# A change to a kernel

A Trainium2 kernel in raw Bass. Each change is traced through the code before it is run; then its result is given, and at the end why.

## The inputs

From the reference program:

~~~python
D_MODEL = 1024
BATCH = 1
SEQ = 128
DEPTH = 2
DEC_BATCH = 1
DEC_SEQ = 256
PAST_LEN = 128
GRID_W = 64
N_EVEN = (DEPTH + 1) // 2
N_ODD = DEPTH // 2
N_MOD = 6
EPS = 1e-6
SSD_HEADDIM = 64
SSD_HEADS = D_MODEL // SSD_HEADDIM
D_SSD = SSD_HEADS * SSD_HEADDIM
SSD_GROUPS = 4
SSD_STATE = 128
SSD_CHUNK = 128
CONV_W = 5
CONV_CH = D_SSD + 2 * SSD_GROUPS * SSD_STATE
D_SGU = D_MODEL
SGU_GROUPS = 4
SGU_GDIM = D_SGU // SGU_GROUPS
SGU_CHUNK = 128
IN_COLS = D_SSD + CONV_CH + 2 * SSD_HEADS + 2 * D_SGU
MLA_HEADS = 8
Q_RANK = 384
KV_RANK = 256
QK_NOPE = 128
QK_ROPE = 64
V_HEAD = 128
QK_DIM = QK_NOPE + QK_ROPE
ROPE_AXIS = QK_ROPE // 2
ROPE_THETA = 10000.0
Q_BLOCK = 128
D_FF = 2816
N_EXPERTS = 8
TOP_K = 2
MOE_BLOCK = 128
kernel_name = 'hybrid_ssd_sgu_mla_dit_step'
~~~

The reference program's inputs, by name, type and shape:

~~~text
x_prompt: float32 [1, 128, 1024]
x_sample: float32 [1, 256, 1024]
c: float32 [1, 1024]
state_ssm: float32 [1, 1, 2, 16, 64, 128]
cache_ckv: float32 [1, 1, 128, 256]
cache_kpe: float32 [1, 1, 128, 64]
c_ctx: float32 [1024]
w_mod: float32 [2, 1024, 6144]
b_mod: float32 [2, 6144]
w_in: float32 [1, 1024, 5152]
conv_w: float32 [1, 5, 2048]
conv_b: float32 [1, 2048]
dt_bias: float32 [1, 2, 16]
a_log: float32 [1, 2, 16]
d_skip: float32 [1, 16]
ssd_norm: float32 [1, 1024]
sgu_norm: float32 [1, 1024]
w_sp: float32 [1, 4, 128, 128]
b_sp: float32 [1, 4, 128]
w_out: float32 [1, 2048, 1024]
ffn_w_gate: float32 [1, 1024, 2816]
ffn_w_up: float32 [1, 1024, 2816]
ffn_w_down: float32 [1, 2816, 1024]
w_dq: float32 [1, 1024, 384]
q_a_norm: float32 [1, 384]
w_uq: float32 [1, 384, 1536]
w_dkv: float32 [1, 1024, 320]
kv_a_norm: float32 [1, 256]
w_ukv: float32 [1, 256, 2048]
q_norm: float32 [1, 192]
k_norm: float32 [1, 192]
w_o: float32 [1, 1024, 1024]
router: float32 [1, 1024, 8]
moe_w_gate: float32 [1, 8, 1024, 2816]
moe_w_up: float32 [1, 8, 1024, 2816]
moe_w_down: float32 [1, 8, 2816, 1024]
~~~

## The kernel

This version passes the check below. Parts that the changes do not touch are left out, as marked.

~~~python
from contextlib import ExitStack
import numpy as np
import concourse.bass as bass
from concourse import mybir
F32 = mybir.dt.float32
I32 = mybir.dt.int32
U32 = mybir.dt.uint32
ACT = mybir.ActivationFunctionType
ALU = mybir.AluOpType
AXX = mybir.AxisListType.X
P = 128
D = 1024
KT = D // P
NT = 3
TOK = NT * P
LAT = 2 * P
EPS = 1e-6
NMOD = 6 * KT
# ... lines 19 to 27 left out
MH, QR, KVR, NOPE, ROPE, VH = 8, 384, 256, 128, 64, 128
QK = NOPE + ROPE
KTILES = 4
# ... lines 31 to 35 left out
RING = 4
SLOT = 4096
BANKS = 8
# ... lines 39 to 50 left out
GU = [(2 * j, 2) for j in range(10)] + [(20, 1), (21, 1)]
GU_LAST = [f0 + n - 1 for f0, n in GU]
# ... lines 53 to 72 left out
def hybrid_trunk(nc, x_prompt, x_sample, c, state_ssm, cache_ckv, cache_kpe, c_ctx, w_mod, b_mod,
# ... lines 74 to 78 left out
    with ctx:
# ... lines 80 to 85 left out
        HTXN = sb("HTXN", [P, 2 * KT * TOK])
# ... lines 87 to 91 left out
        beyond, before = CST[:, 4 * P:5 * P], CST[:, 5 * P:6 * P]
# ... lines 93 to 100 left out
        modT = sb("modT", [P, 2, NMOD, 2])
# ... lines 102 to 106 left out
        bmodc = colT[:, 0, 16:112].rearrange("p (l m) -> p l m", l=2)
# ... lines 108 to 113 left out
        mrow = arena[:, keep_at:keep_at + 1024].rearrange("p (b n) -> p b n", b=2)
# ... lines 115 to 128 left out
        cv_a, raw_a, z_a, u_a, v_a, bt_a, w_a, sgn_r = lay([CCT * CVW, 4 * RAW, NT * D, NT * D, NT * D, NT * 512, 2048, D])
# ... lines 130 to 139 left out
        steps_of = [sgn_r, mrow.rearrange("p b n -> p (b n)")]
# ... lines 141 to 146 left out
        YT = cv_a[:, 0:2 * KT * TOK].rearrange("p (k t) -> p k t", k=2 * KT)
        aT_a, sg_a, tmp_a = lay([FT * TOK, 2 * TOK, 1024])
# ... lines 149 to 151 left out
        (v4_a, kt_a, kp_a, qt_a, qp_a, kq_a, ckvT_a, ckv_a, kpe_a, qaT_a) = lay(
            [KTILES * D, MH * 512, 4 * 512, MH * TOK, 4 * TOK, 2 * MH * QK, 2 * 512, KTILES * KVR, KTILES * ROPE, 3 * TOK])
        VV = v4_a.rearrange("p (k n) -> p k n", k=KTILES)
        kTn = kt_a.rearrange("p (h t) -> p h t", h=MH)
        kTr = kp_a.rearrange("p (h t) -> p h t", h=4)
        qTn = qt_a.rearrange("p (h t) -> p h t", h=MH)
        qTr = qp_a.rearrange("p (h t) -> p h t", h=4)
        kq_v = kq_a.rearrange("p (b n) -> p b n", b=2)
        KQN = kq_v[:, :, 0:D].rearrange("p b (h n) -> p b h n", h=MH)
        KQR = kq_v[:, :, D:].rearrange("p b (h n) -> p b h n", h=MH)
        ckvT = ckvT_a.rearrange("p (k t) -> p k t", k=2)
        ckv = ckv_a.rearrange("p (k n) -> p k n", k=KTILES)
        kpe = kpe_a.rearrange("p (k n) -> p k n", k=KTILES)
        qaT = qaT_a.rearrange("p (k t) -> p k t", k=3)
        xn_a = HTXN[:, KT * TOK:]
        qa = xn_a[:, 0:3 * QR].rearrange("p (t n) -> p t n", t=NT)
# ... lines 168 to 174 stand in the diff
        H2 = XN
        lg_lanes = act_a[:, 0:TOK]
        xe = HTXN[:, 0:NPIECE * KT * P].rearrange("p (i k t) -> p i k t", i=NPIECE, k=KT)
        xrow = XN
# ... lines 179 to 183 left out
        mslot = ([ring_a[:, n * MSLOT:(n + 1) * MSLOT] for n in range(RING * SLOT // MSLOT)]
# ... lines 185 to 232 left out
        ring_full = [sem(f"ring_full{s}") for s in range(RING)]
# ... lines 234 to 243 left out
        xn_ready, x_updated, mod_ready, sv_ready = sems("xn_ready", "x_updated", "mod_ready", "sv_ready")
# ... lines 245 to 251 left out
        mx_ready, pr_ready = sems("mx_ready", "pr_ready")
        ex8_arg, ex8_ready, sel_ready, route_ready = sems("ex8_arg", "ex8_ready", "sel_ready", "route_ready")
        ps_ready, sg5_ready, moe_used = sems("ps_ready", "sg5_ready", "moe_used")
        dest_ready, rows_ready, yrows_ready, order_ready = sems("dest_ready", "rows_ready", "yrows_ready", "order_ready")
        xe_written, y_written = sems("xe_written", "y_written")
        early_loaded, late_loaded = sems("early0", "early1", "early2"), sems("late0", "late1", "late2")
        y_filled, y_whole = sems("y_filled", "y_whole")
# ... lines 259 to 281 stand in the diff
        win = kmaj(w_in[0])
        for j in range(4):
            for first in ((0, 2) if j == 0 else ()):
                mod_chunk(0, first)
            chunk(("xbc", j), (0, win[:, :, D + 512 * j:D + 512 * j + 512]))
            for behind in ((1, 3), (4,), (5,), (6, 7))[j]:
                mod_chunk(0, behind)
        V0 = D + 2048 + 32 + D
        for name, c0 in (("v", V0), ("u", V0 - D), ("z", 0)):
            for j in range(2):
                chunk((name, j), (0, win[:, :, c0 + 512 * j:c0 + 512 * j + 512]))
                if name != "z":
                    mod_chunk(0, MOD_WITH[name] + j)
        for j in range(4):
            chunk(("wout", j), (0, kmaj(w_out[0])[:, :, 256 * j:256 * j + 256]))
        ff_chunks("ffn", ffn_w_gate[0], ffn_w_up[0], ffn_w_down[0])
        chunk("dkv", (0, kmaj(w_dkv[0])))
        chunk("ukv", (0, kmaj(w_ukv[0])))
# ... lines 300 to 311 stand in the diff
        fills, place, turn = [0] * BANKS, {}, [0]
        def filled(label):
            b, n = place[label]
            return bank_full[b], n
        def drained(label):
            b, n = place[label]
            return bank_free[b], n
# ... lines 319 to 324 left out
        for n, label in enumerate(MOE_FILLS):
            MOE_PER[(n + 6) % BANKS] += 1
            MOE_PLACE[label] = ((n + 6) % BANKS, MOE_PER[(n + 6) % BANKS])
        for label, b in ((("y", 0, 0), 2), (("y", 0, 1), 3), (("y", 1, 0), 0), (("y", 1, 1), 1), (("y", 2, 0), 4), (("y", 2, 1), 5),
                         (("T5", 0), 6), (("T5", 1), 7), (("X", 0, 0), 6), (("X", 0, 1), 7)):
# ... lines 330 to 343 left out
        assert PER % MRING == 0
        def moe_landed(label, e):
            n = MOE_CHUNKS.index(label)
            return mslot_full[n % MRING], 16 * (e * (PER // MRING) + n // MRING + 1)
# ... lines 348 to 355 stand in the diff
                 + [("kq", i) for i in range(1, 7)] + [("n", 3)])
        def root_at(label):
            n = ROOTS.index(label)
            return n + 1, stat[:, 8 * n:8 * n + 8]
        const_dram = nc.inline_tensor(consts_np, name="tables").ap()
        iota_dram = nc.inline_tensor(np.tile(np.arange(TOK, dtype=np.float32), (P, 1)), name="slot_numbers").ap()
        x_rows = nc.dram_tensor("expert_rows", [ROWS, D], F32, kind="Internal").ap()
        y_rows = nc.dram_tensor("expert_out", [ROWS, D], F32, kind="Internal").ap()
# ... lines 364 to 367 left out
        def _(pe):
            mm, tp = nc.tensor.matmul, nc.tensor.transpose
            def fill(label, bank=None):
                if bank is None and turn[0] % BANKS == held_bank[0]:
                    turn[0] += 1
                b = turn[0] % BANKS if bank is None else bank
                turn[0] += bank is None
                fills[b] += 1
                place[label] = (b, fills[b])
                if fills[b] > 1:
                    pe.wait_ge(bank_free[b], fills[b] - 1)
                return PSUM[b], bank_full[b]
            def landed(label):
                pe.wait_ge(ring_full[where[label][0]], where[label][1])
            held_bank = [None]
            used = [0]
            def used_amid(label, last):
                used[0] += 1
                last.then_inc(chunk_used, 1)
                released[label] = (chunk_used, used[0])
            def blocks(label, sources):
                bank, full = fill(label)
                for k, src in enumerate(sources):
                    last = tp(bank[:, k * P:(k + 1) * P], src, ident)
                last.then_inc(full, 1)
# ... lines 393 to 395 left out
            bank, full = fill("col")
            tp(bank[:, 0:112], praw[0:112, 0, :], ident[0:112, 0:112])
            tp(bank[:, 112:223], praw[0:111, 1, :], ident[0:111, 0:111]).then_inc(full, 1)
            def to_feature_major(n):
                for t in range(NT):
                    pe.wait_ge(xn_ready, NT * n + t + 1)
                    for half in range(2):
                        blocks(("nt", n, t, half), [XN[:, t, (4 * half + k) * P:(4 * half + k + 1) * P] for k in range(4)])
# ... lines 404 to 407 left out
            def mod_rows(layer, j, at=None):
                label = ("mod", layer, j)
                landed(label)
                w = part(label, KT, 512)
                bank, full = fill(("mr", layer, j), at)
# ... lines 413 to 416 left out
                released[label] = filled(("mr", layer, j))
            def mod_columns(layer, j, at=None):
                pe.wait_ge(*drained(("mr", layer, j)))
                bank, full = fill(("mc", layer, j), at)
                side = MOD_ORDER.index(j) % 2
                for m in range(4):
# ... lines 423 to 436 stand in the diff
                    last = mm(bank[q:q + 32, :], svz[:, k, 30 - 2 * n:62 - 2 * n], w[:, k, :],
                              start=(n == 0 and k < 4), stop=(n == len(group) - 1 and k >= 4))
                if n < len(group) - 1:
# ... lines 440 to 456 stand in the diff
                        for k in range(4):
                            m = which * KT + 4 * half + k
                            last = mm(bank[:, k * P:(k + 1) * P], modT[:, layer, m, s:s + 1].to_broadcast([P, P]), ident, start=True, stop=True)
                        last.then_inc(full, 1)
            def token_major(name, label, lhs, kt, width):
                landed(label)
                w = part(label, kt, width)
                for t in range(NT):
                    bank, full = fill((name, t))
# ... lines 466 to 468 left out
                released[label] = filled((name, NT - 1))
            pe.wait_ge(sv_ready, 1)
            def first_rows(half):
                for t in range(NT):
                    pe.wait_ge(xn_ready, t + 1)
                    blocks(("nt", 0, t, half), [XN[:, t, (4 * half + k) * P:(4 * half + k + 1) * P] for k in range(4)])
# ... lines 475 to 483 left out
            begun = [fill(("xbc", m, "p")) for m in range(4)]
            spare = turn[0] % BANKS
            turn[0] += 1
            def begin(m):
                for k in range(4):
                    mm(begun[m][0][:, 0:TOK], w[:, k, m * P:(m + 1) * P], HT[:, k, :], start=(k == 0), stop=False)
# ... lines 490 to 637 left out
            for t in range(2):
                for half in range(2):
                    pe.wait_ge(*drained(("yu", t, half)))
                bank, full = fill((("wout", 0, "p"), t))
# ... lines 642 to 644 left out
            for t in range(NT):
                pe.wait_ge(yn_ready, t + 1)
                for half in range(2):
                    blocks(("yy", t, half), [Y[:, t, (4 * half + k) * P:(4 * half + k + 1) * P] for k in range(4)])
# ... lines 649 to 658 left out
            bank, full = fill((("wout", 0, "p"), 2))
# ... lines 660 to 662 left out
            released[("wout", 0)] = filled((("wout", 0, "p"), 2))
            for j in range(1, 4):
                token_major(("wout", j, "p"), ("wout", j), YT, 16, 256)
            gate_rows(0, 5, 1)
            to_feature_major(1)
            ht_ready(1)
            for j, (f0, n) in enumerate(GU):
                label = ("ffn", "gu", j)
                landed(label)
                for m in range(n):
                    for name, at in (("g", 0), ("u", 2048)):
                        w = part(label, KT, n * P, at)
                        bank, full = fill((name, f0 + m))
                        for k in range(KT):
# ... lines 677 to 684 stand in the diff
                banks = [fill(("down", dp, t)) for t in range(NT)]
                for fh in range(2):
                    label = ("ffn", "dn", dp, fh)
                    landed(label)
                    w = part(label, FH, 256)
                    for t in range(NT):
                        for f in range(FH):
                            last = mm(banks[t][0][:, 0:256], aT[:, FH * fh + f, t * P:(t + 1) * P], w[:, f, :],
                                      start=(fh == 0 and f == 0), stop=(fh == 1 and f == FH - 1))
                        if fh == 1:
                            last.then_inc(banks[t][1], 1)
                    if fh == 0:
# ... lines 697 to 703 stand in the diff
                blocks(("ckvT", t), [ckv[:, t, k * P:(k + 1) * P] for k in range(2)])
            turn_ckv(3)
            def expand(i):
                kind, t = TILES[i]
                if kind == "k":
                    if i == 0:
                        landed("ukv")
                    pe.wait_ge(*drained(("ckvT", t)))
                    w = part("ukv", 2, 2048)
                    for j in range(4):
                        bank, full = fill(("kv", t, j))
# ... lines 715 to 717 left out
                    released["ukv"] = filled(("kv", t, 3))
                else:
                    pe.wait_ge(*drained(("qaT", t)))
                    for j in range(4):
# ... lines 722 to 724 left out
                        bank, full = fill(("q", t, j))
# ... lines 726 to 728 left out
                        released[("uq", j // 2)] = filled(("q", t, j))
# ... lines 730 to 732 left out
            token_major("dq_p", "dq", HT, KT, QR)
            for t in range(NT):
                pe.wait_ge(ckv_ready, t + 1)
                turn_ckv(t)
            for t in range(NT):
                pe.wait_ge(qa_ready, t + 1)
                blocks(("qaT", t), [qa[:, t, k * P:(k + 1) * P] for k in range(3)])
# ... lines 740 to 779 stand in the diff
                token_major(("wo", j, "p"), ("wo", j), OT, KT, w_)
            gate_rows(1, 5, 3, (0,))
            to_feature_major(3)
            ht_ready(3)
            bank, full = fill("lg_lanes")
            for k in range(KT):
                q = 32 * (k % 4)
                last = mm(bank[q:q + 8, 0:TOK], wrt[:, k, :], HT[:, k, :], start=(k < 4), stop=(k >= 4))
            last.then_inc(full, 1)
            def rows_again(t):
                for half in range(2):
                    blocks(("h2", t, half), [HT[:, 4 * half + k, t * P:(t + 1) * P] for k in range(4)])
            rows_again(0)
            pe.wait_ge(*drained("lg_lanes"))
            bank, full = fill("lg")
# ... lines 795 to 799 left out
            bank, full = fill("rank")
# ... lines 801 to 811 left out
            for q in range(2):
                bank, full = fill(("ga0", q))
# ... lines 814 to 855 left out
            def hidden(e, pieces, kind, j, i):
# ... lines 857 to 861 left out
                if w == 64:
                    parts = [(64 * n, 0, 0, 64, 256 * n, 256) for n in range(2)]
                elif w == 96:
                    parts = ([(32 * n, 0, 32 * n, 32, 0, 384) for n in range(3)]
                             + [(96, P * n, 32 * n, 32, 384, P) for n in range(3)])
                else:
                    parts = [(0, 0, 0, P, 0, 512)]
# ... lines 869 to 885 left out
            def hidden_rest(e, pieces):
                for i in range(NPIECE):
# ... lines 888 to 892 left out
                    if w == 64:
                        parts = [(64 * n, 0, 0, 64, 128 * n, 128) for n in range(2)]
                    elif w == 96:
                        parts = ([(32 * n, 0, 32 * n, 32, 0, 192) for n in range(3)]
                                 + [(96, 64 * n, 32 * n, 32, 192, 64) for n in range(3)])
                    else:
                        parts = [(0, 0, 0, P, 0, 256)]
# ... lines 900 to 967 left out
            def output(e, pieces):
                banks = {}
                for q in range(NDN):
# ... lines 971 to 980 left out
                    for i in (range(len(pieces)) if q == 0 else reversed(range(len(pieces)))):
# ... lines 982 to 985 left out
                        for f in (2 * q, 2 * q + 1):
# ... lines 987 to 991 left out
                            for h in range(2):
# ... lines 993 to 996 left out
                                if f == FT - 1 and w > 64:
                                    last.then_inc(banks[i, h][1], 1)
                            if f == FT - 1 and w == 64:
                                last.then_inc(banks[i, 0][1], 1)
# ... lines 1001 to 1036 left out
            def go_to(e, at, ahead):
# ... lines 1038 to 1043 left out
                for n, v in enumerate(order[:-1]):
                    test = pe.br_eq(variant, v, on_true=body_of(e, v), on_false=f"{at}_not{n + 1}")
                    if n == 0 and ahead is not None:
# ... lines 1047 to 1060 left out
        def _(act):
# ... lines 1062 to 1075 left out
            def evacuate(label, pairs):
                act.wait_ge(*filled(label))
                for out, src in pairs:
                    last = copy(out, src)
                last.then_inc(drained(label)[0], 1)
            def bank_of(label):
                return PSUM[place[label][0]]
            def mod_row(layer, j):
                n = MOD_ORDER.index(j)
# ... lines 1085 to 1094 stand in the diff
                        act.wait_ge(x_updated, NT * (n - 1) + t + 1)
                    square_sum(("n", n), t, X[:, t, :], XN[:, t, :])
            def modulated(n, layer, i, tiles=range(NT), half=0):
                for t in tiles:
# ... lines 1099 to 1101 left out
                    for k in range(4 * half, 4 * half + 4):
                        last = act_fn(HT[:, k, t * P:(t + 1) * P], bank_of(label)[:, (k % 4) * P:(k % 4 + 1) * P], ACT.Identity,
                                      bias=modT[:, layer, i * KT + k, s:s + 1], scale=modT[:, layer, (i + 1) * KT + k, s:s + 1])
                    last.then_inc(drained(label)[0], 1)
            def gates(n, sides=(0, 1)):
                for s in sides:
                    for half in range(2):
                        evacuate(("gb", n, s, half), [(GB[:, s, 512 * half:512 * half + 512], bank_of(("gb", n, s, half))[:, :])])
# ... lines 1110 to 1132 left out
            act.wait_ge(mod_ready, 1)
# ... lines 1134 to 1143 left out
            act.dma_start(wrt[:, :, :], kmaj(router[0])).then_inc(small_loaded, 16)
# ... lines 1145 to 1222 left out
            gates(0)
            act.wait_ge(state_out, 32)
            for t in range(NT):
                for half in range(2):
                    label = ("yu", t, half)
                    evacuate(label, [(YT[:, 8 + 4 * half:12 + 4 * half, t * P:(t + 1) * P], bank_of(label)[:, :].rearrange("p (k t) -> p k t", k=4))])
# ... lines 1229 to 1240 left out
            gates(1)
            modulated(1, 0, 3)
            for f in range(FT):
                act.wait_ge(*filled(("g", f)))
# ... lines 1245 to 1255 stand in the diff
            def expanded(i):
                kind, t = TILES[i]
                if i >= 2:
                    act.wait_ge(*filled(("hT", i - 2, 2)))
                for j in range(4):
                    if kind == "k":
                        b = bank_of(("kv", t, j))[:, :].rearrange("p (h n) -> p h n", h=2)
                        evacuate(("kv", t, j), [(KQN[:, i % 2, 2 * j:2 * j + 2, :], b[:, :, 0:NOPE]),
                                                (VV[:, t, 256 * j:256 * j + 256].rearrange("p (h n) -> p h n", h=2), b[:, :, NOPE:])])
                    else:
                        b = bank_of(("q", t, j))[:, 0:384].rearrange("p (h n) -> p h n", h=2)
                        evacuate(("q", t, j), [(KQN[:, i % 2, 2 * j:2 * j + 2, :], b[:, :, 0:NOPE]),
                                               (KQR[:, i % 2, 2 * j:2 * j + 2, :], b[:, :, NOPE:])])
                if kind == "k":
# ... lines 1270 to 1273 left out
                    copy(KQR[:, i % 2, :, :], kpe[:, t, :].unsqueeze(1).broadcast_to([P, MH, ROPE])).then_inc(kpe_ready, 1)
# ... lines 1275 to 1282 left out
                root(("kq", i), MH)
            def turned(i):
                kind, t = TILES[i]
                n_to, r_to = (kTn, kTr) if kind == "k" else (qTn, qTr)
# ... lines 1287 to 1295 left out
            for t in range(NT):
                evacuate(("dkv_p", t), [(ckv[:, t, :], bank_of(("dkv_p", t))[:, 0:KVR]), (kpe[:, t, :], bank_of(("dkv_p", t))[:, KVR:KVR + ROPE])])
# ... lines 1298 to 1301 left out
            for t in range(NT):
                evacuate(("dq_p", t), [(qa[:, t, :], bank_of(("dq_p", t))[:, 0:QR])])
# ... lines 1304 to 1316 left out
            for i in range(1, len(TILES)):
                expanded(i)
                turned(i - 1)
            turned(len(TILES) - 1)
# ... lines 1321 to 1330 stand in the diff
                kn = P if t == 0 else TOK
                act.wait_ge(mx_ready, n + 1)
                if n >= 4:
                    act.wait_ge(*filled(("pT", n - 4)))
                act_fn(PR[:, n % 4, 0:kn], bank_of(("s", n))[:, 0:kn], ACT.Exp, bias=nmx[:, n:n + 1], scale=QK ** -0.5,
# ... lines 1336 to 1343 stand in the diff
            modulated(3, 1, 3)
            evacuate("lg_lanes", [(lg_lanes, bank_of("lg_lanes")[:, 0:TOK])])
            for t in range(NT):
                evacuate(("h2", t, 0), [(H2[:, t, 0:512], bank_of(("h2", t, 0))[:, :])])
            evacuate(("ga0", 0), [(xe[:, 0, 0:4, :].rearrange("p k t -> p (k t)"), bank_of(("ga0", 0))[:, :])])
            gates(3, (1,))
# ... lines 1350 to 1387 left out
        def _(dve):
# ... lines 1389 to 1398 left out
            def bank_of(label):
                return PSUM[place[label][0]]
# ... lines 1401 to 1407 left out
            def normalise(n):
                dve.wait_ge(sq_done, sq_at[("n", n)])
                r = inverse_root(("n", n), NT, D)
                for t in range(NT):
                    v.tensor_scalar(XN[:, t, :], X[:, t, :], r[:, t:t + 1], None, ALU.mult).then_inc(xn_ready, 1)
            def modulated(n, layer, i, tiles=range(NT), half=1):
                for t in tiles:
# ... lines 1415 to 1417 left out
                    for k in range(4 * half, 4 * half + 4):
                        last = v.tensor_scalar(HT[:, k, t * P:(t + 1) * P], bank_of(label)[:, (k % 4) * P:(k % 4 + 1) * P],
                                               modT[:, layer, (i + 1) * KT + k, s:s + 1], modT[:, layer, i * KT + k, s:s + 1], ALU.mult, ALU.add)
                    last.then_inc(drained(label)[0], 1)
            def add_bias(layer, j):
                label = ("mc", layer, j)
# ... lines 1424 to 1444 stand in the diff
                for t in range(NT):
                    s = 0 if t == 0 else 1
                    label = (name, j, t) if name == "down" else ((name, j, "p"), t)
# ... lines 1448 to 1456 left out
                    v.tensor_tensor(o, bank_of(label)[:, 0:width], GB[:, s, n0:n0 + width], ALU.mult).then_inc(drained(label)[0], 1)
                    dve.wait_ge(*drained(label))
                    x = X[:, t, n0:n0 + width]
# ... lines 1460 to 1475 left out
            def first_scales(js, half):
                for j in js:
                    add_bias(0, j)
                for j in js:
                    dve.wait_ge(*drained(("mc", 0, j)))
                sc = modT[:, 0, KT + 4 * half:KT + 4 * half + 4, :]
# ... lines 1482 to 1485 left out
            first_scales((1, 3), 1).then_inc(mod_ready, 1)
            dve.wait_ge(mod_ready, 1)
# ... lines 1488 to 1500 left out
            v.tensor_tensor(dtx.rearrange("p (t n) -> p t n", t=NT), bank_of("dt")[:, 0:96].rearrange("p (t n) -> p t n", t=NT),
                            dtb_r.unsqueeze(1).broadcast_to([P, NT, 32]), ALU.add).then_inc(drained("dt")[0], 1)
# ... lines 1503 to 1519 left out
            v.scalar_tensor_tensor(dtA.rearrange("p (t n) -> p t n", t=NT), dtt.rearrange("p (t n) -> p t n", t=NT), -1.0,
                                   aexp.unsqueeze(1).broadcast_to([P, NT, 32]), ALU.mult, ALU.mult).then_inc(dta_ready, 1)
# ... lines 1522 to 1554 left out
            for t in range(NT):
                dve.wait_ge(*drained(("xs", t, 0)))
                dve.wait_ge(*drained(("xs", t, 1)))
                v.tensor_tensor(Y[:, t, :].rearrange("p (h d) -> p h d", h=HEADS), XS[:, t, :].rearrange("p (h d) -> p h d", h=HEADS),
                                dsk_r.unsqueeze(2).broadcast_to([P, HEADS, HD]), ALU.mult).then_inc(y_begun, 1)
            dve.wait_ge(y_begun, NT)
            def add_state_output(t, d, halves_=(0, 1)):
                for half in halves_:
# ... lines 1563 to 1566 left out
                    v.tensor_tensor(o.rearrange("p (h d) -> p h d", h=8), bank_of(label)[:, :].rearrange("p (h d) -> p h d", h=8),
                                    e8_.unsqueeze(2).broadcast_to([P, 8, HD]), ALU.mult).then_inc(drained(label)[0], 1)
# ... lines 1569 to 1609 left out
            for i, (t, g) in enumerate(TURNS):
# ... lines 1611 to 1624 left out
            for t in range(NT):
                dve.wait_ge(sq_done, sq_at[("y", t)])
                r = inverse_root(("y", t), 1, D)
# ... lines 1628 to 1636 left out
            dve.wait_ge(x_updated, NT)
            normalise(1)
            modulated(1, 0, 3)
            for f in range(FT):
                dve.wait_ge(*drained(("g", f)))
# ... lines 1642 to 1648 stand in the diff
            normalise(2)
            modulated(2, 1, 0)
            def head_norm(i):
                kind, t = TILES[i]
# ... lines 1653 to 1655 left out
                then(v.tensor_reduce(cols, junk[:, 0:D].rearrange("p (h n) -> p h n", h=MH), AXX, ALU.add))
                hr = small[:, 256:264]
                then(v.tensor_reduce(hr, junk[:, D:].rearrange("p (h n) -> p h n", h=MH), AXX, ALU.add))
                then(v.tensor_tensor(cols, cols, hr, ALU.add))
                r = inverse_root(("kq", i), MH, QK)
                gain = kn_r if kind == "k" else qn_r
                r8 = r[:, 0:MH].unsqueeze(2)
                v.tensor_tensor(KQN[:, b, :, :], KQN[:, b, :, :], r8.broadcast_to([P, MH, NOPE]), ALU.mult)
                last = v.tensor_tensor(KQR[:, b, :, :], KQR[:, b, :, :], r8.broadcast_to([P, MH, ROPE]), ALU.mult)
# ... lines 1665 to 1668 left out
                then(v.tensor_tensor(KQR[:, b, :, :], KQR[:, b, :, :], gain[:, NOPE:].unsqueeze(1).broadcast_to([P, MH, ROPE]), ALU.mult))
                pe_ = KQR[:, b, :, :].rearrange("p h (a f m) -> p h a f m", a=2, f=2)
                x1, x2 = pe_[:, :, :, 0, :], pe_[:, :, :, 1, :]
                co = cosT[t - 1].unsqueeze(1).broadcast_to([P, MH, 2, 16])
                si = sinT[t - 1].unsqueeze(1).broadcast_to([P, MH, 2, 16])
# ... lines 1674 to 1679 left out
            def turned(i):
                kind, t = TILES[i]
                n_to = kTn if kind == "k" else qTn
# ... lines 1683 to 1699 left out
            def maximum(n):
                h, t = HEAD_TILES[n]
                kn = P if t == 0 else TOK
                dve.wait_ge(*filled(("s", n)))
                then(v.reduce_max(nmx[:, n:n + 1], bank_of(("s", n))[:, 0:kn], AXX))
                v.tensor_scalar(nmx[:, n:n + 1], nmx[:, n:n + 1], -QK ** -0.5, None, ALU.mult).then_inc(mx_ready, 1)
            def head_out(h):
                dve.wait_ge(*filled(("o", h)))
                v.tensor_copy(OT[:, h, :], bank_of(("o", h))[:, 0:TOK]).then_inc(drained(("o", h))[0], 1)
            maximum(0)
            maximum(1)
            for n, (h, t) in enumerate(HEAD_TILES):
                kn = P if t == 0 else TOK
                if n + 2 < len(HEAD_TILES):
                    maximum(n + 2)
                dve.wait_ge(*drained(("s", n)))
# ... lines 1716 to 1723 stand in the diff
            dve.wait_ge(x_updated, 3 * NT)
            normalise(3)
            modulated(3, 1, 3)
            dve.wait_ge(iota_loaded, 16)
# ... lines 1728 to 1759 left out
            def other(a):
                return a.unsqueeze(1).broadcast_to([P, NE, NE])
            def own(a):
                return a.unsqueeze(2).broadcast_to([P, NE, NE])
# ... lines 1764 to 1895 left out
        def _(pool):
# ... lines 1897 to 1901 left out
            def dt_a_steps(i):
# ... lines 1903 to 1906 left out
                g_.tensor_tensor(steps_of[i % 2].rearrange("p (d h l) -> p d h l", d=2, h=HPG),
                                 CST[:, P:3 * P].rearrange("p (d l) -> p d l", d=2).unsqueeze(2).broadcast_to([P, 2, HPG, P]),
                                 a.unsqueeze(3).broadcast_to([P, 2, HPG, P]), ALU.mult).then_inc(r_ready, 1)
# ... lines 1910 to 1915 left out
            pool.wait_ge(*filled(("mc", 0, "group")))
# ... lines 1917 to 1991 left out
            for t in range(NT):
                gather_out(late_y, t, 2, late_loaded[t])
        @block.sync
# ... lines 1995 to 2003 stand in the diff
            load(0)
            sp.dma_start(X[:, 0, :], x_prompt[0]).then_inc(x_loaded, 16)
            sp.dma_start(X[:, 1:3, :], x_sample[0].rearrange("(t p) d -> p t d", p=P)).then_inc(x_loaded, 16)
            for n in range(1, RING + 2):
                load(n)
            sp.dma_start(praw[:, 2:6, :], w_sp[0].rearrange("g t s -> t g s")).then_inc(wsp_loaded, 16)
            first_v = [l for l, _ in chunks].index(("v", 0))
            for n in range(RING + 2, first_v):
                load(n)
            sp.wait_ge(*filled("wsp"))
            sp.dma_start(st_raw, state_ssm[0, 0].rearrange("d (i hh) q n -> (hh q) d i n", hh=2)).then_inc(st_loaded, 16)
            for k in range(2):
                sp.dma_start(y_rows[TOK * k:TOK * k + P], x_prompt[0]).then_inc(y_filled, 16)
                sp.dma_start(y_rows[TOK * k + P:TOK * k + TOK], x_sample[0]).then_inc(y_filled, 16)
            first_wout = [l for l, _ in chunks].index(("wout", 2))
            for n in range(first_v, first_wout):
                load(n)
            for d in range(2):
                sp.wait_ge(*drained(("cst", d, 0)))
                sp.wait_ge(*drained(("cst", d, 1)))
                sp.dma_start(new_state[0, 0, d].rearrange("(i hh) q n -> (hh q) i n", hh=2), cst[:, d, :, :]).then_inc(state_out, 16)
            first_mla = [l for l, _ in chunks].index("dkv")
            for n in range(first_wout, first_mla):
                load(n)
            sp.dma_start(ckv[:, 3, :], cache_ckv[0, 0]).then_inc(cache_loaded, 16)
            sp.dma_start(kpe[:, 3, :], cache_kpe[0, 0]).then_inc(cache_loaded, 16)
            for n in range(first_mla, first_mla + 3):
                load(n)
            sp.wait_ge(ckv_ready, 3)
            sp.dma_start(new_ckv[0, 0], ckv[:, 0, :]).then_inc(kv_out, 16)
            sp.dma_start(new_kpe[0, 0], kpe[:, 0, :]).then_inc(kv_out, 16)
            for n in range(first_mla + 3, STATIC):
                load(n)
            turn_at = [0]
            def moe_load(n):
# ... lines 2039 to 2044 left out
                    src = (wt[0, bass.ds(e, 1), 4 * hk * P:(4 * hk + 4) * P, 512 * j:512 * j + 512] if j < HC
                           else wt[0, bass.ds(e, 1), :, 512 * j:])
                src = src.rearrange("a (k p) n -> p (a k) n", p=P)
                k = src.shape[1]
# ... lines 2049 to 2057 stand in the diff
            sp.wait_ge(x_updated, 3 * NT)
            sp.dma_start(iota, iota_dram).then_inc(iota_loaded, 16)
            for n in range(MRING, PER):
                sp.wait_ge(moe_used, n - MRING + 1)
                moe_load(n)
            sp.wait_ge(order_ready, 1)
            for p in range(1, NE):
                turn_at.append(sp.value_load(order_i[0:1, p:p + 1], min_val=0, max_val=NE - 1))
            for n in range(PER, NE * PER):
                sp.wait_ge(moe_used, n - MRING + 1)
                moe_load(n)
            for t in range(NT):
                dst = y_prompt[0] if t == 0 else y_sample[0, (t - 1) * P:t * P, :]
                for h in range(2):
                    sp.wait_ge(x_updated, 3 * NT + 2 * NT + 2 * t + h + 1)
                    sp.dma_start(dst[:, 512 * h:512 * h + 512], X[:, t, 512 * h:512 * h + 512]).then_inc(y_out, 16)
            sp.wait_ge(state_out, 32)
            sp.wait_ge(kv_out, 32)
            sp.wait_ge(y_out, 96)
_INS = ['x_prompt', 'x_sample', 'c', 'state_ssm', 'cache_ckv', 'cache_kpe', 'c_ctx', 'w_mod', 'b_mod',
        'w_in', 'conv_w', 'conv_b', 'dt_bias', 'a_log', 'd_skip', 'ssd_norm', 'sgu_norm', 'w_sp', 'b_sp', 'w_out',
        'ffn_w_gate', 'ffn_w_up', 'ffn_w_down', 'w_dq', 'q_a_norm', 'w_uq', 'w_dkv', 'kv_a_norm', 'w_ukv',
        'q_norm', 'k_norm', 'w_o', 'router', 'moe_w_gate', 'moe_w_up', 'moe_w_down']
_OUTS = [((1, 128, 1024), 'float32'), ((1, 256, 1024), 'float32'), ((1, 1, 2, 16, 64, 128), 'float32'),
         ((1, 1, 128, 256), 'float32'), ((1, 1, 128, 64), 'float32')]
def kernel(**inputs):
# ... lines 2084 to 2093 left out
    for i, (shape, dtype) in enumerate(_OUTS):
# ... lines 2095 to 2099 left out
~~~

## The check

Each version is built for the chip and then run in the instruction-level simulator with its race detector on. The run must end, and the outputs must be finite and agree with the reference within bounds. A version can fail by a data race, a semaphore race, a deadlock, NaN or inf, wrong values, a read of memory that it has not written, or a refusal by the build. The simulator fills memory that was never written with NaN and refuses most reads of bytes that still belong to an earlier tile.

## Change 1, to the kernel above

~~~diff
--- before.py
+++ after.py
@@ -168,7 +168,7 @@
         junk = xn_a[:, 1152:1152 + MH * QK]
         rt = xn_a[:, 1152:1152 + 1024].rearrange("p (b h a m) -> p b h a m", b=4, h=MH, a=2)
         PR = kq_a[:, 0:4 * TOK].rearrange("p (b n) -> p b n", b=4)
-        PT = xn_a[:, 768:768 + 2 * 896].rearrange("p (b n) -> p b n", b=2)
+        PT = [xn_a[:, 0:896], xn_a[:, 896:1792], xn_a[:, 1792:2688], kq_a[:, 4 * TOK:4 * TOK + 896]]
         OT = HT
         (act_a, sgm_a, yt_a, ps_a, iota) = lay([9216, 2 * NPIECE * 512, NPIECE * D, NT * TOK, TOK])
         sgm = sgm_a.rearrange("p (b i n) -> p b i n", b=2, i=NPIECE)
@@ -259,23 +259,27 @@
         xrow_loaded = [sem(f"xrow_loaded{i}") for i in range(NPIECE)]
         MOD_WITH = {"v": 8, "u": 10}
         MOD_ORDER = [0, 2, 1, 3]
-        MOD_GROUP = [list(range(4, 12)), list(range(12))]
+        MOD_GROUP = [(0, list(range(4, 12))), (1, list(range(4))), (1, list(range(4, 12)))]
         def kmaj(w):
             return w.rearrange("(k p) n -> p k n", p=P)
         chunks, where, released = [], {}, {}
         full_at = [0] * RING
-        def chunk(label, *parts):
-            s = len(chunks) % RING
+        in_slot, holder = {}, [None] * RING
+        next_slot = [0]
+        def chunk(label, *parts, slot=None):
+            s = next_slot[0] % RING if slot is None else slot
+            next_slot[0] = s + 1
+            in_slot[label], holder[s] = holder[s], label
             full_at[s] += 16 * len(parts)
             where[label] = (s, full_at[s])
             chunks.append((label, parts))
-        def mod_chunk(layer, j):
-            chunk(("mod", layer, j), (0, kmaj(w_mod[layer])[:, :, 512 * j:512 * j + 512]))
+        def mod_chunk(layer, j, slot=None):
+            chunk(("mod", layer, j), (0, kmaj(w_mod[layer])[:, :, 512 * j:512 * j + 512]), slot=slot)
         def ff_chunks(label, wg, wu, wd):
             for j, (f0, n) in enumerate(GU):
                 chunk((label, "gu", j), (0, kmaj(wg)[:, :, P * f0:P * (f0 + n)]),
                       (2048, kmaj(wu)[:, :, P * f0:P * (f0 + n)]))
-                if label == "ffn":
+                if j < 4:
                     mod_chunk(1, j)
             for dp, fh in DN:
                 chunk((label, "dn", dp, fh), (0, kmaj(wd)[:, FH * fh:FH * (fh + 1), 256 * dp:256 * dp + 256]))
@@ -300,12 +304,11 @@
         chunk("dq", (0, kmaj(w_dq[0])))
         for j in range(2):
             chunk(("uq", j), (0, kmaj(w_uq[0])[:, :, 768 * j:768 * j + 768]))
-        WO_PARTS = 2 + (-(len(chunks) + 2)) % RING
-        WO_W = -(-D // (16 * WO_PARTS)) * 16
-        WO_COLS = [(n, min(WO_W, D - n)) for n in range(0, D, WO_W)][:WO_PARTS]
+        for j in range(4, 12):
+            mod_chunk(1, j, where["dq" if j in (4, 5, 6, 8, 10) else "ukv"][0])
+        WO_COLS = [(n, D // RING) for n in range(0, D, D // RING)]
         for j, (n0, w_) in enumerate(WO_COLS):
-            chunk(("wo", j), (0, kmaj(w_o[0])[:, :, n0:n0 + w_]))
-        assert len(chunks) % RING == 0 and sum(w_ for _, w_ in WO_COLS) == D
+            chunk(("wo", j), (0, kmaj(w_o[0])[:, :, n0:n0 + w_]), slot=j)
         STATIC = len(chunks)
         def part(label, k, n, at=0):
             return ring[:, where[label][0], at:at + k * n].rearrange("p (k n) -> p k n", k=k)
@@ -348,8 +351,8 @@
         def moe_part(label, k):
             return mslot[MOE_CHUNKS.index(label) % MRING].rearrange("p (k n) -> p k n", k=k)
         TILES = [("k", 3), ("k", 0), ("k", 1), ("k", 2), ("q", 0), ("q", 1), ("q", 2)]
-        HEAD_TILES = [(h, t) for h in range(MH) for t in range(NT)]
-        AHEAD = 3
+        HEAD_TILES = [(2 * p + side, t) for p in range(MH // 2) for t in range(NT) for side in range(2)]
+        PAIRS_AHEAD = 2
         TURNS = [(t, g) for t in range(NT) for g in range(GROUPS)]
         w_release, sq_at, added = {}, {}, {}
         ROOTS = ([("n", 0), "v", ("y", 0), ("y", 1), ("y", 2), ("n", 1), ("n", 2), ("kq", 0), "ckv", "qa"]
@@ -423,14 +426,15 @@
                     last = mm(bank[:, 2 * m:2 * m + 2], mrow[:, side, m * P:(m + 1) * P], pick[:, 0:2], start=True, stop=True)
                 last.then_inc(full, 1)
             def mod_grouped(layer, j):
-                label, group = ("mod", layer, j), MOD_GROUP[layer]
+                g = next(g for g, (l, js) in enumerate(MOD_GROUP) if l == layer and j in js)
+                label, group = ("mod", layer, j), MOD_GROUP[g][1]
                 n = group.index(j)
                 landed(label)
                 w = part(label, KT, 512)
                 if n == 0:
                     pe.wait_ge(svz_ready, 1)
-                    bank, full = fill(("mr", layer, "group"))
-                    held_bank[0] = place["mr", layer, "group"][0]
+                    bank, full = fill(("mr", g, "group"))
+                    held_bank[0] = place["mr", g, "group"][0]
                 bank = PSUM[held_bank[0]]
                 for k in range(KT):
                     q = 32 * (k % 4)
@@ -440,17 +444,17 @@
                     used_amid(label, last)
                 else:
                     last.then_inc(bank_full[held_bank[0]], 1)
-                    released[label] = filled(("mr", layer, "group"))
+                    released[label] = filled(("mr", g, "group"))
                     held_bank[0] = None
-            def mod_group_columns(layer):
-                pe.wait_ge(*drained(("mr", layer, "group")))
-                bank, full = fill(("mc", layer, "group"))
-                n = 2 * len(MOD_GROUP[layer])
+            def mod_group_columns(g):
+                pe.wait_ge(*drained(("mr", g, "group")))
+                bank, full = fill(("mc", g, "group"))
+                n = 2 * len(MOD_GROUP[g][1])
                 for m in range(4):
                     last = mm(bank[:, 32 * m:32 * m + n], mrow[:, 0, m * P:(m + 1) * P], pick[:, 0:n], start=True, stop=True)
                 last.then_inc(full, 1)
             def gate_rows(layer, which, n, sides=(0, 1)):
-                pe.wait_ge(mod_ready, layer + 2)
+                pe.wait_ge(mod_ready, 2 * layer + 2)
                 for s in sides:
                     for half in range(2):
                         bank, full = fill(("gb", n, s, half))
@@ -677,8 +681,10 @@
                             last = mm(bank[:, 0:TOK], w[:, k, m * P:(m + 1) * P], HT[:, k, :], start=(k == 0), stop=(k == KT - 1))
                         last.then_inc(full, 1)
                 released[label] = filled(("u", f0 + n - 1))
-                mod_grouped(1, j)
-            mod_group_columns(1)
+                if j < 4:
+                    mod_grouped(1, j)
+                if j == 4:
+                    mod_group_columns(1)
             pe.wait_ge(*drained(("u", FT - 1)))
             pe.wait_ge(*drained(("u", FT - 2)))
             for dp in range(4):
@@ -697,7 +703,6 @@
                         used_amid(label, last)
                     else:
                         released[label] = filled(("down", dp, NT - 1))
-            gate_rows(1, 2, 2)
             to_feature_major(2)
             pe.wait_ge(cache_loaded, 32)
             def turn_ckv(t):
@@ -740,40 +745,53 @@
             for i in range(len(TILES)):
                 if i + 1 < len(TILES):
                     expand(i + 1)
+                if i > 0:
+                    mod_grouped(1, 3 + i)
                 pe.wait_ge(kq_ready, i + 1)
                 for q in range(2):
                     blocks(("hT", i, q), [KQN[:, i % 2, 4 * q + k, :] for k in range(4)])
                 blocks(("hT", i, 2), [kq_v[:, i % 2, D + k * P:D + (k + 1) * P] for k in range(4)])
+            mod_grouped(1, 10)
             for i in range(len(TILES)):
                 for q in range(3):
                     pe.wait_ge(*drained(("hT", i, q)))
-            def scores(n):
-                h, t = HEAD_TILES[n]
-                bank, full = fill(("s", n))
-                r = 64 * (h % 2)
-                k0, kn = (0, P) if t == 0 else (P, 3 * P)
-                mm(bank[:, 0:kn], qTn[:, h, t * P:(t + 1) * P], kTn[:, h, k0:k0 + kn], start=True, stop=False)
-                mm(bank[:, 0:kn], qTr[r:r + 64, h // 2, t * P:(t + 1) * P], kTr[r:r + 64, h // 2, k0:k0 + kn],
-                   start=False, stop=True).then_inc(full, 1)
+            def scores(m):
+                pair = [(n,) + HEAD_TILES[n] for n in (2 * m, 2 * m + 1)]
+                banks = [fill(("s", n)) for n, _, _ in pair]
+                for (_, h, t), (bank, _) in zip(pair, banks):
+                    k0, kn = (0, P) if t == 0 else (P, 3 * P)
+                    mm(bank[:, 0:kn], qTn[:, h, t * P:(t + 1) * P], kTn[:, h, k0:k0 + kn], start=True, stop=False)
+                for (_, h, t), (bank, full) in zip(pair, banks):
+                    r = 64 * (h % 2)
+                    k0, kn = (0, P) if t == 0 else (P, 3 * P)
+                    mm(bank[:, 0:kn], qTr[r:r + 64, h // 2, t * P:(t + 1) * P], kTr[r:r + 64, h // 2, k0:k0 + kn],
+                       start=False, stop=True).then_inc(full, 1)
             def values(h):
                 for t in range(NT):
-                    pe.wait_ge(*drained(("pT", NT * h + t)))
+                    pe.wait_ge(*drained(("pT", HEAD_TILES.index((h, t)))))
                 bank, full = fill(("o", h))
-                mm(bank[:, 0:P], VV[:, 0, h * VH:(h + 1) * VH], PT[:, h % 2, 0:P], start=True, stop=True)
+                mm(bank[:, 0:P], VV[:, 0, h * VH:(h + 1) * VH], PT[h % 4][:, 0:P], start=True, stop=True)
                 for k in range(3):
-                    last = mm(bank[:, P:3 * P], VV[:, 1 + k, h * VH:(h + 1) * VH], PT[:, h % 2, P + 256 * k:P + 256 * k + 256],
+                    last = mm(bank[:, P:3 * P], VV[:, 1 + k, h * VH:(h + 1) * VH], PT[h % 4][:, P + 256 * k:P + 256 * k + 256],
                               start=(k == 0), stop=(k == 2))
                 last.then_inc(full, 1)
-            for n in range(AHEAD):
-                scores(n)
-            for n, (h, t) in enumerate(HEAD_TILES):
-                if n + AHEAD < len(HEAD_TILES):
-                    scores(n + AHEAD)
-                pe.wait_ge(pr_ready, n + 1)
-                blocks(("pT", n), [PR[:, n % 4, k * P:(k + 1) * P] for k in range(1 if t == 0 else 3)])
-                if t == 1 and h > 0:
-                    values(h - 1)
+            for m in range(PAIRS_AHEAD):
+                scores(m)
+            mod_grouped(1, 11)
+            for m in range(len(HEAD_TILES) // 2):
+                if m == 2:
+                    mod_group_columns(2)
+                if m + PAIRS_AHEAD < len(HEAD_TILES) // 2:
+                    scores(m + PAIRS_AHEAD)
+                for n in (2 * m, 2 * m + 1):
+                    h, t = HEAD_TILES[n]
+                    pe.wait_ge(pr_ready, n + 1)
+                    blocks(("pT", n), [PR[:, n % 4, k * P:(k + 1) * P] for k in range(1 if t == 0 else 3)])
+                    if t == 1 and h > 1:
+                        values(h - 2)
+            values(MH - 2)
             values(MH - 1)
+            gate_rows(1, 2, 2)
             for h in range(MH):
                 pe.wait_ge(*drained(("o", h)))
             for j, (_, w_) in enumerate(WO_COLS):
@@ -1085,10 +1103,10 @@
                 if n >= 2:
                     act.wait_ge(*filled(("mc", layer, MOD_ORDER[n - 2])))
                 evacuate(("mr", layer, j), [(mrow[:, n % 2, :], bank_of(("mr", layer, j))[:, :])])
-            def mod_group(layer):
-                if layer == 0:
+            def mod_group(g):
+                if g == 0:
                     act.wait_ge(*filled(("mc", 0, MOD_ORDER[2])))
-                evacuate(("mr", layer, "group"), [(mrow[:, 0, :], bank_of(("mr", layer, "group"))[:, :])])
+                evacuate(("mr", g, "group"), [(mrow[:, 0, :], bank_of(("mr", g, "group"))[:, :])])
             def norm_squares(n):
                 for t in range(NT):
                     if n > 0:
@@ -1245,11 +1263,11 @@
                 if f >= 2:
                     act.wait_ge(*drained(("u", f - 2)))
                 act_fn(sg[:, f % 2, :], bank_of(("g", f))[:, 0:TOK], ACT.Silu).then_inc(drained(("g", f))[0], 1)
-            mod_group(1)
+                if f == GU_LAST[4]:
+                    mod_group(1)
             norm_squares(2)
             root(("n", 2), NT)
             act.wait_ge(mod_ready, 3)
-            gates(2)
             modulated(2, 1, 0)
             def ckv_turned(t):
                 evacuate(("ckvT", t), [(ckvT[:, :, t * P:(t + 1) * P], bank_of(("ckvT", t))[:, 0:2 * P].rearrange("p (k t) -> p k t", k=2))])
@@ -1321,10 +1339,12 @@
             def probs_turned(n):
                 h, t = HEAD_TILES[n]
                 b = bank_of(("pT", n))
+                if t == 0 and h >= 4:
+                    act.wait_ge(*filled(("o", h - 4)))
                 if t == 0:
-                    pair = (PT[:, h % 2, 0:P], b[:, 0:P])
+                    pair = (PT[h % 4][:, 0:P], b[:, 0:P])
                 else:
-                    pair = (PT[:, h % 2, P:896].rearrange("p (k q) -> p k q", k=3)[:, :, (t - 1) * P:t * P],
+                    pair = (PT[h % 4][:, P:896].rearrange("p (k q) -> p k q", k=3)[:, :, (t - 1) * P:t * P],
                             b[:, 0:TOK].rearrange("p (k q) -> p k q", k=3))
                 evacuate(("pT", n), [pair])
             for n, (h, t) in enumerate(HEAD_TILES):
@@ -1336,8 +1356,11 @@
                        accum_out=psum_[:, n:n + 1]).then_inc(drained(("s", n))[0], 1)
                 if n >= 2:
                     probs_turned(n - 2)
+                if n == 3:
+                    mod_group(2)
             probs_turned(len(HEAD_TILES) - 2)
             probs_turned(len(HEAD_TILES) - 1)
+            gates(2)
             norm_squares(3)
             root(("n", 3), NT)
             gates(3, (0,))
@@ -1424,21 +1447,23 @@
                 dve.wait_ge(*filled(label))
                 v.tensor_tensor(modT[:, layer, 4 * j:4 * j + 4, :], bank_of(label)[:, 0:8].rearrange("p (m s) -> p m s", s=2),
                                 bmodc[:, layer, 4 * j:4 * j + 4].unsqueeze(2).broadcast_to([P, 4, 2]), ALU.add).then_inc(drained(label)[0], 1)
-            def add_group_bias(layer):
-                label, j0, n = ("mc", layer, "group"), MOD_GROUP[layer][0], len(MOD_GROUP[layer])
+            def add_group_bias(g):
+                layer, js = MOD_GROUP[g]
+                label, j0, n = ("mc", g, "group"), js[0], len(js)
                 dve.wait_ge(*filled(label))
                 for m in range(4):
-                    last = v.tensor_tensor(modT[:, layer, 4 * j0 + m:NMOD:4, :],
+                    last = v.tensor_tensor(modT[:, layer, 4 * j0 + m:4 * (j0 + n):4, :],
                                            bank_of(label)[:, 32 * m:32 * m + 2 * n].rearrange("p (j s) -> p j s", s=2),
-                                           bmodc[:, layer, 4 * j0 + m:NMOD:4].unsqueeze(2).broadcast_to([P, n, 2]), ALU.add)
+                                           bmodc[:, layer, 4 * j0 + m:4 * (j0 + n):4].unsqueeze(2).broadcast_to([P, n, 2]), ALU.add)
                 last.then_inc(drained(label)[0], 1)
-            def one_plus_scale(layer, scales):
-                dve.wait_ge(*drained(("mc", layer, "group")))
+            def one_plus_scale(g, scales):
+                layer = MOD_GROUP[g][0]
+                dve.wait_ge(*drained(("mc", g, "group")))
                 for i in scales:
                     sc = modT[:, layer, i * KT:(i + 1) * KT, :]
                     last = v.tensor_scalar(sc, sc, 1.0, None, ALU.add)
                 last.then_inc(mod_ready, 1)
-                dve.wait_ge(mod_ready, layer + 2)
+                dve.wait_ge(mod_ready, g + 2)
             def gated_update(name, j, n0, width, final, n):
                 if j == 0:
                     added.clear()
@@ -1642,7 +1667,7 @@
                 dve.wait_ge(*filled(("u", f)))
                 v.tensor_tensor(aT[:, f, :], sg[:, f % 2, :], bank_of(("u", f))[:, 0:TOK], ALU.mult).then_inc(drained(("u", f))[0], 1)
             add_group_bias(1)
-            one_plus_scale(1, (1, 4))
+            one_plus_scale(1, (1,))
             for dp in range(4):
                 gated_update("down", dp, 256 * dp, 256, dp == 3, 1)
             dve.wait_ge(x_updated, 2 * NT)
@@ -1716,8 +1741,12 @@
                 then(v.reciprocal(psum_[:, n:n + 1], psum_[:, n:n + 1]))
                 pr = PR[:, n % 4, 0:kn]
                 v.tensor_scalar(pr, pr, psum_[:, n:n + 1], None, ALU.mult).then_inc(pr_ready, 1)
-                if t == 2 and h > 0:
-                    head_out(h - 1)
+                if n == 6:
+                    add_group_bias(2)
+                    one_plus_scale(2, (4,))
+                if t == 2 and h > 1:
+                    head_out(h - 2)
+            head_out(MH - 2)
             head_out(MH - 1)
             for j, (n0, w_) in enumerate(WO_COLS):
                 gated_update("wo", j, n0, w_, j == len(WO_COLS) - 1, 2)
@@ -1995,9 +2024,9 @@
         def _(sp):
             def load(n):
                 label, parts = chunks[n]
-                s = n % RING
-                if n >= RING:
-                    sp.wait_ge(*released[chunks[n - RING][0]])
+                s = where[label][0]
+                if in_slot[label] is not None:
+                    sp.wait_ge(*released[in_slot[label]])
                 for at, src in parts:
                     k, w = src.shape[1], src.shape[2]
                     sp.dma_start(ring[:, s, at:at + k * w].rearrange("p (k n) -> p k n", k=k), src).then_inc(ring_full[s], 16)
@@ -2049,9 +2078,10 @@
                 sp.dma_start(mslot[n % MRING].rearrange("p (k n) -> p k n", k=k), src).then_inc(mslot_full[n % MRING], 16)
             for n in range(RING * SLOT // MSLOT):
                 if n % 2 == 0:
-                    sp.wait_ge(*released[chunks[STATIC - RING + n // 2][0]])
+                    sp.wait_ge(*released[holder[n // 2]])
                 moe_load(n)
             sp.wait_ge(kq_ready, len(TILES))
+            sp.wait_ge(*filled(("mc", 2, "group")))
             sp.wait_ge(kv_out, 32)
             for n in range(RING * SLOT // MSLOT, MRING):
                 moe_load(n)
~~~

### Trace

1. Hunks in order.
- `PT` becomes four 896-column buffers: three in `xn_a[0:2688]`, one in `kq_a[1536:2432]`.
- `MOD_GROUP` becomes three groups; `chunk` gains `slot`, `in_slot`, `holder`; `ff_chunks` queues mod chunks only for j<4.
- Mod chunks (1,4..11) go to the slots of "dq" or "ukv"; four wo chunks of 256 columns go to slots 0..3.
- `HEAD_TILES` interleaves head pairs; `PAIRS_AHEAD = 2`.
- `mod_grouped`, `mod_group_columns`: labels by group g; `gate_rows` waits `mod_ready >= 2*layer+2`.
- PE ffn loop: group 1 at j<4, its columns at j==4; `gate_rows(1,2,2)` moves behind attention.
- PE hT loop and attention: group 2 matmuls, paired `scores`, `values(h-2)`.
- ACT: `mod_group(g)`; `mod_group(1)` at `f == GU_LAST[4]`; `gates(2)` moves; new wait on ("o",h-4); `mod_group(2)` at n==3.
- DVE: group slices, `one_plus_scale(g, ...)`, group 2 at n==6, `head_out(h-2)`.
- SP: `load` by `in_slot`, MoE waits by `holder`, new wait on ("mc",2,"group").

2. Ring slots for group 2. Call the slots dkv=s, ukv=s+1, dq=s+2, uq0=s+3, uq1=s. Slot dq takes j=4,5,6,8,10; slot ukv takes 7,9,11. PE at i=1 runs `expand(2)`, then mod4, which needs dq released by `token_major("dq_p")`, earlier. mod5 loads after mod4's `used_amid`, mod6 after mod5's. mod7 needs `released["ukv"]`, last set to ("kv",2,3) in `expand(3)` at i=2; mod7 is used at i=4. mod8 follows mod6 (i=3), mod9 follows mod7, mod10 follows mod8, mod11 follows mod9. SP order is 4..11 and each wait names earlier PE work. The wo loads wait on uq1, mod11 (filled ("mr",2)), mod10, uq0 in some order, all before PE's wo matmuls. `sp.wait_ge(ckv_ready, 3)` comes before uq0's load, as before. No ring cycle here.

3. Group 1 and `mod_ready`. Group 1 holds a bank over j=0..3, and `fill` skips `held_bank`. `last.then_inc(bank_full...)` comes at n=3. `GU_LAST[4]` = 8+2-1 = 9. PE at j=4 fills g8,u8,g9,u9, then `pe.wait_ge(*drained(("mr", 1, "group")))`. ACT evacuates ("mr",1) after Silu f=9, which needs drained(u7) from DVE; DVE f=7 needs only Silu 7 and filled u7. That wait is met. Counts: `first_scales` gives 1, groups 0, 1, 2 give 2, 3, 4. `gate_rows(0,5,1)` waits 2, `gate_rows(1,...)` waits 4, ACT waits 3 before `modulated(2,1,0)`, which reads columns 0..15, i.e. j 0..3. The counts agree.

4. Is the ("mr",1) bank asked for too early? It is filled after j=3 (f=6,7) and stays undrained until ACT reaches f=9. After `held_bank[0] = None` the rotation can return to it. Take the group bank as B, filled after g0,u0,g1,u1. j=1 fills B+1..B+4. j=2 fills B+5,B+6,B+7, skips B, and takes B+1. j=3 takes B+2..B+5. j=4 takes g8=B+6, u8=B+7, g9=B, u9=B+1. The hold is released by then, so `fill(("g", 9))` lands on B.

5. Checking that skip. At `fill(("mr",1,"group"))`, `turn` = T with T%8 = B, then T+1. j=1 uses T+1..T+4. j=2: g4=T+5, u4=T+6, g5=T+7; u5 finds T+8 ≡ B held, so turn becomes T+9. j=3: g6=T+10, u6=T+11, g7=T+12, u7=T+13. `mod_grouped(1,3)` ends the group and sets `held_bank[0] = None`. j=4: g8=T+14, u8=T+15, g9=T+16 ≡ B. `mod_grouped` makes no fill for n>0, so the count stands. This is step 4's result.

6. What g9 waits on. `fill` does `fills[b] += 1` and `pe.wait_ge(bank_free[b], fills[b] - 1)`. The previous fill of B is ("mr",1,"group"), so PE waits for its drain before the matmuls of g9. The only increment is in ACT's `evacuate(("mr", g, "group"), ...)` from `mod_group(1)`. In ACT's loop this is placed under `if f == GU_LAST[4]`, after `act.wait_ge(*filled(("g", f)))` for f=9 and after the Silu of f=9. ACT therefore waits for filled(g9), which PE increments only after its g9 matmuls. PE stands before those matmuls waiting on bank_free[B], which ACT increments only after passing filled(g9). Step 3 closed only the explicit wait in `mod_group_columns` and missed this implicit one. No other drain can fill the count: bank_free[B] counts drains of B, all earlier ones total fills-2, and the next is ("mr",1).

7. Could unseen lines shift the rotation? The ffn loop body is printed whole between the context and the hunk: two fills for each m, over `for m in range(n)` with n=2 for j<10. Lines 404 to 416 concern other functions. `fill` is printed in full. The cycle is PE → bank_free[B] → ACT → bank_full[B] at the g9 count → PE. For filled(g9) = (bank_full[B], n+1) ACT cannot pass on the ("mr") increment, which gives only n. The hang is fixed by the instruction order and holds on every schedule.

8. Later places, briefly. ("mc",1) is filled at j=4 but `add_group_bias(1)` runs on DVE only after the whole f loop. Eight fills later the rotation returns to that bank (mc=T+18; g10..u12 take T+19..T+24, g13=T+25, u13=T+26). PE would wait on the drain of ("mc",1), while DVE waits on filled(u13). That is a second certain cycle, behind the first.

9. Paired `scores`: the two rope matmuls use rows 0..63 and 64..127 but write separate banks, so the Trainium skill page "PSUM — Partial Sum Buffer" rule against different row tiles in one bank is not broken between them. `PT[3]` at 1536..2432 lies past `PR` (0..1536) and inside `kq_a` (3072). PT reuse is guarded by the new ("o",h-4) wait. None of this is reached.

10. Weighing. The first fault met is the cycle of steps 5 to 7 in the ffn loop of layer 0. It is certain on every schedule and comes before all attention changes. Step 8's cycle would follow if it were absent. Nothing ahead of it in the changed code shows a race or a build refusal: the slices `4*j0+m:4*(j0+n):4` give n entries, within `NMOD` = 48. The forecast is a deadlock at PE's fill of ("g",9).

Verdict before the run: it deadlocks (chance of passing: 3 in 100).

### Result

The version deadlocked.

~~~text
DeadlockException: Deadlock detected!
simulate(): machine quiescent with 40 timeline(s) still parked — deadlock:
  Core 0: ACT waits for PE, PE waits for ACT.
  The program has branches, so an instruction said to be still to come may never run.
  Core 0: ACT is stuck at I-40964 (EventSemaphore, just before kernel.py:1265): bank_full1 (Sem116) is 20 and must be >= 21. PE I-1446 (Matmult, kernel.py:681) would add 1, b
~~~

## Trying a fix

Step 6 found it: ACT's wait for `bank_full1` 21 is its wait for `("g", 9)`, the add at line 681 is PE's, and PE needs the drain in `mod_group(1)`. The message is cut after "would add 1, b". Step 8 names the same slip on DVE, mended too.

~~~diff
--- before.py
+++ after.py
@@ -1264,5 +1264,5 @@
                     act.wait_ge(*drained(("u", f - 2)))
                 act_fn(sg[:, f % 2, :], bank_of(("g", f))[:, 0:TOK], ACT.Silu).then_inc(drained(("g", f))[0], 1)
-                if f == GU_LAST[4]:
+                if f == GU_LAST[3]:
                     mod_group(1)
             norm_squares(2)
@@ -1667,6 +1667,7 @@
                 dve.wait_ge(*filled(("u", f)))
                 v.tensor_tensor(aT[:, f, :], sg[:, f % 2, :], bank_of(("u", f))[:, 0:TOK], ALU.mult).then_inc(drained(("u", f))[0], 1)
-            add_group_bias(1)
-            one_plus_scale(1, (1,))
+                if f == GU_LAST[4]:
+                    add_group_bias(1)
+                    one_plus_scale(1, (1,))
             for dp in range(4):
                 gated_update("down", dp, 256 * dp, 256, dp == 3, 1)
~~~

ACT drains the group after f=7, when PE has only `mod_grouped(1, 3)` left, so g9 gets its bank. DVE drains `("mc", 1, "group")` after f=9, before u13 needs that bank. PE's fill order is unchanged. In attention, recounting puts s6 on group 2's bank and pT7 on its columns' bank, both drained in time. The remaining risk is a hidden overlap of `mrow` or of the later expert slots with live attention buffers. Chance of passing: 77 in 100.

The patched version passed the check.

The run confirms that the patched version ends with right values; it was not run on a chip. The patch cures both cycles and gives up no part of the change. DVE now waits for the group's columns between f=9 and f=10, and PE fills them before g10. The `add_group_bias(1)` move was not tested alone. The forecast's s6 and pT7 banks assume that left-out lines add no fills.

## Why change 1 failed

The rule comes from the code: `fill` waits for the bank's previous drain, and only `held_bank` is skipped. An engine that owes that drain must therefore reach it before it waits on anything PE produces behind that `fill`. Before the change the group spanned all twelve j, so the hold lasted through the last g and u fill.

A chip would hang too (not run): the waits are explicit semaphores in the code, and the Trainium skill page "Debugging Trainium Hangs" names unsatisfiable semaphore waits as a cause of hangs.

The trace in hindsight. Steps 5 to 7 decided it, and they hold. Step 3's "That wait is met" is false of PE's wait for the drain of ("mr",1): the Silu of f=9 also needs filled ("g",9), which never comes, as step 6 then found.

Step 2's "No ring cycle here" rested partly on left-out lines, such as the wait for uq; the patched version ran those loads to the end.

Step 8's second cycle recounts correctly (mc=T+18, u13=T+26). No run showed it, because the patch mended it together with the first. DVE can drain that bank after any f from 9 to 12.

Step 9 left `mod_group(2)` at `n == 3` untraced. After its hold ends come s4, s5, pT0, pT1, s6, s7, pT2, pT3, one of which reuses that bank. The printed lines give 38 fills under the hold, which makes it s6. At `n == 3` ACT needs pT1 filled, and PE fills pT1 before s6, so no third cycle follows. The patched version keeps `n == 3` and did not deadlock.

To carry over. When the end of an accumulation group that holds a PSUM bank in a round-robin `fill` is moved, or the drain of its bank is, count the fills from its release to the next return to that bank, and check that the draining engine reaches the evacuation without first waiting on that fill or on anything that PE does behind it. Do the same for the bank of each result that the group leads to.
